# A change to a kernel

A Trainium2 kernel in Tile for eight cores. Each change is traced through the code before it is run; then its result is given, and at the end why.

## The reference

~~~python
import math
import jax, jax.numpy as jnp
from jax import lax
import numpy as np
D_MODEL = 1024
BATCH = 1
SEQ = 256
DEPTH = 1
CHUNK = 64
NORM_EPS = 1e-5
SB_HEADS = 8
SB_HEAD_DIM = 64
SB_WIDTH = SB_HEADS * SB_HEAD_DIM
Q_BLOCK = 128
POOL_WINDOWS = (2, 4, 8, 16)
POOL_GROUPS = len(POOL_WINDOWS)
POOL_GROUP_DIM = 128
POOL_WIDTH = POOL_GROUPS * POOL_GROUP_DIM
MIX_WIDTH = SB_WIDTH + POOL_WIDTH
IN_PROJ_WIDTH = 3 * SB_WIDTH + POOL_WIDTH
N_EXPERTS = 32
TOP_K = 4
D_FF = D_MODEL
SWIGLU_LIMIT = 7.0
SWIGLU_ALPHA = 1.702
EXPERT_BLOCK = 256
kernel_name = "stickbreak_pool_hybrid_moe"
def rms_norm(x, g):
    xf = x.astype(jnp.float32)
    y = xf * lax.rsqrt(jnp.mean(xf * xf, axis=-1, keepdims=True) + NORM_EPS)
    return (y * g.astype(jnp.float32)).astype(x.dtype)
def stick_breaking_attention(q, k, v):
    B, S, H, dh = q.shape
    scale = 1.0 / math.sqrt(dh)
    qh = q.transpose(0, 2, 1, 3).astype(jnp.float32)
    kh = k.transpose(0, 2, 1, 3).astype(jnp.float32)
    vh = v.transpose(0, 2, 1, 3).astype(jnp.float32)
    n_blocks = S // Q_BLOCK
    q_blocks = qh.reshape(B, H, n_blocks, Q_BLOCK, dh).transpose(2, 0, 1, 3, 4)
    starts = jnp.arange(n_blocks, dtype=jnp.int32) * Q_BLOCK
    key_pos = jnp.arange(S, dtype=jnp.int32)[None, :]
    def one_block(args):
        q_blk, t0 = args
        z = jnp.einsum('bhqd,bhkd->bhqk', q_blk, kh) * scale
        qry_pos = t0 + jnp.arange(Q_BLOCK, dtype=jnp.int32)[:, None]
        past = key_pos < qry_pos
        log_keep = jnp.where(past, jax.nn.log_sigmoid(-z), 0.0)
        after = lax.cumsum(log_keep, axis=3, reverse=True) - log_keep
        a = jnp.where(past, jnp.exp(jax.nn.log_sigmoid(z) + after), 0.0)
        return jnp.einsum('bhqk,bhkd->bhqd', a, vh)
    out = lax.map(one_block, (q_blocks, starts))
    out = out.transpose(1, 0, 3, 2, 4).reshape(B, S, H, dh)
    return out.astype(q.dtype)
def multiscale_pool(u, w_pool, pool_scale):
    B, S, _ = u.shape
    p = u.reshape(B, S, POOL_GROUPS, POOL_GROUP_DIM).astype(jnp.float32)
    c0 = jnp.concatenate([jnp.zeros((B, 1, POOL_GROUPS, POOL_GROUP_DIM), jnp.float32),
                          jnp.cumsum(p, axis=1)], axis=1)
    win = jnp.array(POOL_WINDOWS, dtype=jnp.int32)
    t = jnp.arange(S, dtype=jnp.int32)[:, None]
    lo = jnp.maximum(t + 1 - win[None, :], 0)
    cnt = (t + 1 - lo).astype(jnp.float32)
    lower = c0[:, lo, jnp.arange(POOL_GROUPS)[None, :], :]
    mix = (c0[:, 1:] - lower) / cnt[None, :, :, None] - p
    y = jnp.einsum('bsgc,gcd->bsgd', mix, w_pool.astype(jnp.float32))
    y = y * pool_scale.astype(jnp.float32)
    return y.reshape(B, S, POOL_WIDTH).astype(u.dtype)
def expert_ffn(xb, e, w_gate_up, b_gate_up, w_down, b_down):
    gu = xb @ w_gate_up[e] + b_gate_up[e]
    gate = jnp.minimum(gu[:, :D_FF], SWIGLU_LIMIT)
    up = jnp.clip(gu[:, D_FF:], -SWIGLU_LIMIT, SWIGLU_LIMIT)
    h = (up + 1.0) * gate * jax.nn.sigmoid(SWIGLU_ALPHA * gate)
    return h @ w_down[e] + b_down[e]
def moe_ffn(h, w_router, b_router, w_gate_up, b_gate_up, w_down, b_down):
    B, S, D = h.shape
    n_tok = B * S
    xf = h.reshape(n_tok, D)
    logits = (xf @ w_router + b_router).astype(jnp.float32)
    top_val, top_idx = lax.top_k(logits, TOP_K)
    gates = jax.nn.softmax(top_val, axis=-1)
    n_assign = n_tok * TOP_K
    flat_e = top_idx.reshape(-1).astype(jnp.int32)
    flat_tok = jnp.arange(n_assign, dtype=jnp.int32) // TOP_K
    order = jnp.argsort(flat_e)
    se, stok, sgate = flat_e[order], flat_tok[order], gates.reshape(-1)[order]
    counts = jnp.bincount(flat_e, length=N_EXPERTS)
    padded = (counts + EXPERT_BLOCK - 1) // EXPERT_BLOCK * EXPERT_BLOCK
    start = jnp.cumsum(counts) - counts
    pend = jnp.cumsum(padded)
    pstart = pend - padded
    dest = pstart[se] + (jnp.arange(n_assign, dtype=jnp.int32) - start[se])
    n_blocks = -(-n_assign // EXPERT_BLOCK) + N_EXPERTS
    buf = jnp.zeros((n_blocks * EXPERT_BLOCK, D), xf.dtype).at[dest].set(xf[stok])
    block_e = jnp.minimum(
        jnp.searchsorted(pend, jnp.arange(n_blocks, dtype=jnp.int32) * EXPERT_BLOCK, side='right'),
        N_EXPERTS - 1).astype(jnp.int32)
    yb = lax.map(lambda a: expert_ffn(a[0], a[1], w_gate_up, b_gate_up, w_down, b_down),
                 (buf.reshape(n_blocks, EXPERT_BLOCK, D), block_e))
    y_rows = yb.reshape(-1, D)[dest].astype(jnp.float32) * sgate[:, None]
    out = jax.ops.segment_sum(y_rows, stok, num_segments=n_tok)
    return out.reshape(B, S, D).astype(h.dtype)
def setup_float32(seed: int = 0) -> dict:
    key = jax.random.key(0)
    ks = jax.random.split(key, 17)
    f32 = jnp.float32
    nrm = lambda k, shape, s: jax.random.normal(k, shape, f32) * s
    L = DEPTH
    return {
        "x": jax.random.normal(ks[0], (BATCH, SEQ, D_MODEL), f32),
        "norm1_g": 1.0 + nrm(ks[1], (L, D_MODEL), 0.02),
        "w_in": nrm(ks[2], (L, D_MODEL, IN_PROJ_WIDTH), D_MODEL ** -0.5),
        "sb_norm_g": 1.0 + nrm(ks[3], (L, SB_WIDTH), 0.02),
        "w_pool": nrm(ks[4], (L, POOL_GROUPS, POOL_GROUP_DIM, POOL_GROUP_DIM), POOL_GROUP_DIM ** -0.5),
        "pool_scale": 1.0 + nrm(ks[5], (L, POOL_GROUPS, POOL_GROUP_DIM), 0.02),
        "w_out": nrm(ks[6], (L, MIX_WIDTH, D_MODEL), MIX_WIDTH ** -0.5),
        "norm2_g": 1.0 + nrm(ks[7], (L, D_MODEL), 0.02),
        "w_router": nrm(ks[8], (L, D_MODEL, N_EXPERTS), D_MODEL ** -0.5),
        "b_router": nrm(ks[9], (L, N_EXPERTS), 0.01),
        "w_gate_up": nrm(ks[10], (L, N_EXPERTS, D_MODEL, 2 * D_FF), D_MODEL ** -0.5),
        "b_gate_up": nrm(ks[11], (L, N_EXPERTS, 2 * D_FF), 0.02),
        "w_down": nrm(ks[12], (L, N_EXPERTS, D_FF, D_MODEL), D_FF ** -0.5),
        "b_down": nrm(ks[13], (L, N_EXPERTS, D_MODEL), 0.02),
        "final_norm_g": 1.0 + nrm(ks[14], (D_MODEL,), 0.02),
    }
def reference_float32(x, norm1_g, w_in, sb_norm_g, w_pool, pool_scale, w_out, norm2_g,
              w_router, b_router, w_gate_up, b_gate_up, w_down, b_down, final_norm_g):
    B, S, _ = x.shape
    for layer in range(DEPTH):
        h = rms_norm(x, norm1_g[layer])
        proj = h @ w_in[layer]
        q = proj[..., :SB_WIDTH].reshape(B, S, SB_HEADS, SB_HEAD_DIM)
        k = proj[..., SB_WIDTH:2 * SB_WIDTH].reshape(B, S, SB_HEADS, SB_HEAD_DIM)
        v = proj[..., 2 * SB_WIDTH:3 * SB_WIDTH].reshape(B, S, SB_HEADS, SB_HEAD_DIM)
        u = proj[..., 3 * SB_WIDTH:]
        sb = stick_breaking_attention(q, k, v)
        sb = rms_norm(sb, sb_norm_g[layer].reshape(SB_HEADS, SB_HEAD_DIM)).reshape(B, S, SB_WIDTH)
        pool = multiscale_pool(u, w_pool[layer], pool_scale[layer])
        x = x + jnp.concatenate([sb, pool], axis=-1) @ w_out[layer]
        h2 = rms_norm(x, norm2_g[layer])
        x = x + moe_ffn(h2, w_router[layer], b_router[layer], w_gate_up[layer],
                        b_gate_up[layer], w_down[layer], b_down[layer])
    return rms_norm(x, final_norm_g)
_drawn_inputs = setup_float32
def setup_float32(seed=0):
    import zlib
    import numpy as np
    out = dict(_drawn_inputs(seed))
    spreads = {}
    factors = {'b_router': 2.869, 'b_gate_up': 6.653, 'b_down': 7.547, 'final_norm_g': 2.869}
    for name, (base, spread) in spreads.items():
        noise = np.random.default_rng([zlib.crc32(name.encode()), seed]).standard_normal(out[name].shape)
        drawn = base * np.exp(spread * noise) if base else spread * noise
        out[name] = __import__('jax').numpy.asarray(drawn.astype(out[name].dtype))
    for name, factor in factors.items():
        out[name] = (out[name] * factor).astype(out[name].dtype)
    return out
def setup_inputs():
    return {k: jnp.asarray(v).astype(jnp.bfloat16) for k, v in setup_float32(0).items()}
def reference(**inputs):
    out = reference_float32(**{k: v.astype(jnp.float32) for k, v in inputs.items()})
    return jax.tree.map(lambda v: v.astype(jnp.bfloat16), out)
~~~

## The kernel

This version passes the check below. Parts that the changes do not touch are left out, as marked.

~~~python
import numpy as np
import concourse.bass as bass
from concourse import mybir
BF = mybir.dt.bfloat16
F32 = mybir.dt.float32
U32 = mybir.dt.uint32
I32 = mybir.dt.int32
A = mybir.AluOpType
ACTF = mybir.ActivationFunctionType
ALL = ("core_a", "core_b", "hbm")
P = 128
CAP = 64
EPS = 1e-5
SYNC = mybir.DependencyInfo(mybir.DependencyClass.Sync, mybir.DependencyReason.DATA)
def input_shard_spec():
    return {
        "w_gate_up": (None, ALL, None, None),
        "b_gate_up": (None, ALL, None),
        "w_down": (None, ALL, None, None),
        "b_down": (None, ALL, None),
    }
def kernel(tc, ins, outs):
    nc = tc.nc
    with nc.allow_non_contiguous_dma(reason="small strided loads"):
        _body(tc, nc, ins, outs[0])
def _body(tc, nc, ins, out):
    from contextlib import ExitStack
    wtab = nc.inline_tensor(
        np.array([[2.0 ** (c // 2 + 1)] for c in range(8)], dtype=np.float32), name="wtab"
    )
    with ExitStack() as es:
        pers = es.enter_context(tc.sbuf_pool(name="pers", bufs=1))
        wpool = es.enter_context(tc.sbuf_pool(name="wts", bufs=3))
        og = pers.tile([P, 2176], BF, name="og")
        recv1 = og[:].rearrange("p (c n) -> p c n", c=2)
        og8 = og[:, 0:2048].rearrange("p (a n) -> p a n", a=8)
        allh = pers.tile([P, 8, 256], BF, name="allh")
        gk = pers.tile([P, 2, 4], F32, name="gk")
        rv = [pers.tile([P, 2, 256], BF, name=f"rv{q}") for q in range(4)]
        cc = es.enter_context(
            tc.collective(
                replica_groups=[list(range(8))],
                shared_outs=[og[:], allh[:], gk[:]] + [r[:] for r in rv],
                sems=9,
            )
        )
        s_rs, s_h, s_g = cc.sems[0:3]
        s_f = cc.sems[3:5]
        s_q = cc.sems[5:9]
        fs = ExitStack()
        front = fs.enter_context(tc.sbuf_pool(name="front", bufs=1))
        ps = ExitStack()
        psF = ps.enter_context(tc.psum_pool(name="psF", bufs=1))
        x_sb = front.tile([P, 2, 1024], BF, name="x_sb", tag="x4")
        gv = front.tile([8, P], BF, name="gv")
        win = front.tile([P, 8, 320], BF, name="win")
        wwin = front.tile([P, 1], F32, name="wwin")
        wo = front.tile([P, 1024], BF, name="wo")
        wr = front.tile([P, 8, 32], BF, name="wr")
        gv2 = front.tile([8, P], BF, name="gv2")
        gsb16 = front.tile([P, 2], BF, name="gsb16")
        wpl = front.tile([P, 64], BF, name="wpl")
        xq = pers.tile([P, 256], BF, name="xq")
        br = front.tile([32, 32], BF, name="br")
        gq = front.tile([P, 256], BF, name="gq")
# ... lines 66 to 73 stand in the diff
        def wload(dst, src):
            d = load(dst, src)
            if len(wdmas) >= 3:
                tc.add_manual_dep(d.ins, wdmas[-3].ins.name, SYNC, reason="keep the DMA queue short")
# ... lines 78 to 95 stand in the diff
            load(gv2[:], ins["norm2_g"][0].rearrange("(k p) -> k p", p=P))
            load(wr[:], ins["w_router"][0].rearrange("(k p) e -> p k e", p=P))
            yield
            load(
                gsb16[0:64, 0:1],
                ins["sb_norm_g"][0, bass.ds(pid * 64, 64)].rearrange("(p o) -> p o", o=1),
            )
            load(
                gsb16[64:128, 1:2],
                ins["pool_scale"][0].rearrange("g d -> (g d)")[bass.ds(pid * 64, 64)].rearrange("(p o) -> p o", o=1),
            )
            yield
            load(
                wpl[:],
                ins["w_pool"][0].rearrange("g c d -> (g c) d")[bass.ds(grp * 128, 128), bass.ds((pid % 2) * 64, 64)],
            )
            yield
            for q in range(4):
                for c in range(2):
                    load(
                        xq[q * 32 + c * 16 : q * 32 + c * 16 + 16],
                        ins["x"][0, bass.ds(pid * 32, 32), q * 256 : q * 256 + 256].rearrange("(t c) n -> c t n", c=2)[c],
                    )
                yield
            for q in range(4):
                load(gq[q * 32 : q * 32 + 32], rows(ins["norm2_g"][0], q))
            yield
            load(br[:], ins["b_router"][0:1, :].to_broadcast([32, 32]))
            load(bgu[0:4], ins["b_gate_up"][0])
            load(bdn[0:4], ins["b_down"][0])
            yield
            for q in range(4):
                load(gf[q * 32 : q * 32 + 32], rows(ins["final_norm_g"], q))
        more = late_loads()
        wg, wd = [], []
        for e in range(4):
            g = wpool.tile([P, 8, 2048], BF, name="wg")
            d = wpool.tile([P, 8, 1024], BF, name="wd")
            gsrc = ins["w_gate_up"][0, e].rearrange("(k p) n -> p k n", p=P)
            dsrc = ins["w_down"][0, e].rearrange("(k p) n -> p k n", p=P)
            for i in range(8):
                if e < 3:
                    wload(g[:, i], gsrc[:, i])
                else:
                    b, j, hh = i // 4, i // 2 % 2, i % 2
                    o = slice(j * 1024 + hh * 512 + b * 256, j * 1024 + hh * 512 + b * 256 + 256)
                    wload(g[:, :, o], gsrc[:, :, o])
                if e + i > 0:
                    next(more, None)
            for q in (0, 2, 1, 3):
                for ks in [slice(0, 8)] if e < 3 or q < 3 else [slice(0, 4), slice(4, 8)]:
                    wload(d[:, ks, q * 256 : q * 256 + 256], dsrc[:, ks, q * 256 : q * 256 + 256])
                next(more, None)
            wg.append(g)
            wd.append(d)
        dmy = pers.tile([1, 2], F32, name="dmy")
        nc.vector.memset(dmy[:], 0.0)
        nc.scalar.activation(dmy[:, 1:2], dmy[:, 0:1], ACTF.Sigmoid)
        nhalf = pers.tile([P, 1], F32, name="nhalf")
        nc.vector.memset(nhalf[:], -0.5)
        def rsqrt(dst, src, scale, sbuf=False):
# ... lines 157 to 162 stand in the diff
        nc.vector.tensor_copy(d0[:], d0i[:])
        ident = pers.tile([P, P], BF, name="ident")
        nc.vector.tensor_scalar(ident[:], d0[:], 0.0, None, A.is_equal)
        identf = pers.tile([P, P], F32, name="identf")
        nc.vector.tensor_scalar(identf[:], d0[:], 0.0, None, A.is_equal)
        inv = front.tile([P, 384], F32, name="inv")
        nc.vector.memset(inv[:, 128:256], 0.0)
        nc.vector.tensor_scalar(inv[:, 0:128], d0[:], 0.0, None, A.is_ge)
        nc.vector.tensor_scalar(inv[:, 256:384], d0[:], 0.0, None, A.is_ge)
        neg = front.tile([P, 384], BF, name="neg", tag="neg")
        nc.vector.tensor_scalar(neg[:], inv[:], -1e30, None, A.mult)
        dts = front.tile([P, 2, 256], F32, name="dts", tag="aT")
        nc.gpsimd.iota(dts[:], pattern=[[-128, 2], [1, 256]], base=0, channel_multiplier=-1, allow_small_or_imprecise_dtypes=True)
        tp1 = front.tile([P, 256], F32, name="tp1", tag="keep")
        nc.gpsimd.iota(tp1[:], pattern=[[1, 256]], base=1, channel_multiplier=0, allow_small_or_imprecise_dtypes=True)
        iot = pers.tile([P, 64], F32, name="iot")
        nc.gpsimd.iota(iot[:], pattern=[[1, 64]], base=0, channel_multiplier=0, allow_small_or_imprecise_dtypes=True)
        onesb = pers.tile([P, P], BF, name="onesb")
        nc.gpsimd.memset(onesb[:], 1.0)
        lb = pers.tile([P, P], BF, name="lb")
        tmod = front.tile([P, P], I32, name="tmod")
        nc.vector.tensor_scalar(tmod[:], d0i[:], 31, None, A.bitwise_and)
        t16 = front.tile([P, 16], I32, name="t16")
        nc.vector.tensor_scalar(t16[:], d0i[:, 0:16], 15, None, A.bitwise_and)
        sel = pers.tile([P, 2, 32], BF, name="sel")
        self_ = front.tile([P, 2, 32], F32, name="self_")
        bq = pers.tile([P, P], F32, name="bq")
        gT_ps = psF.tile([P, 8], BF, name="gT_ps", tag="b7")
        nc.tensor.transpose(gT_ps[:], gv[:], ident[0:8, 0:8])
        gT = front.tile([P, 8], F32, name="gT")
        nc.vector.tensor_copy(gT[:], gT_ps[:])
        ss1 = front.tile([P, 2], F32, name="ss1")
        junk = front.tile([P, 1024], BF, name="junk", tag="mpool")
        rs1 = front.tile([P, 2], F32, name="rs1")
        nc.scalar.activation(junk[:], x_sb[:, 0], ACTF.Square, accum_out=ss1[:, 0:1])
        hi = front.tile([P, 8, 256], BF, name="hi", tag="hi")
        lo = front.tile([P, 8, 256], BF, name="lo", tag="lo")
        xT_ps = [psF.tile([P, 2, 256], BF, name=f"xT_ps{i}", tag=f"b{i}") for i in range(4)]
        for k in range(8):
            o = xT_ps[k // 2][:, k % 2]
            for c in range(2):
                nc.tensor.transpose(o[:, c * 128 : c * 128 + 128], x_sb[:, c, k * 128 : k * 128 + 128], ident[:])
            nc.scalar.activation(hi[:, k], o, ACTF.Copy, scale=gT[:, k : k + 1])
# ... lines 206 to 211 stand in the diff
            for i, xt in enumerate((hi, lo)):
                nc.tensor.matmul(qk_ps[:], win[:, k, 0:128], xt[:, k], start=k + i == 0, stop=k + i == 8)
            for c in range(2):
                for i, xt in enumerate((hi, lo)):
# ... lines 216 to 228 stand in the diff
        vu = front.tile([P, 2, 192], F32, name="vu")
        for c in range(2):
            nc.scalar.activation(vu[:, c], vu_ps[c][:], ACTF.Copy, scale=rs1[:, c : c + 1])
        z_ps = psF.tile([P, 384], F32, name="z_ps", tag="b0")
        nc.tensor.matmul(z_ps[:], ident[:], neg[:], start=True, stop=False)
        nc.tensor.matmul(z_ps[:, 0:128], qkT[:, 0, 0:128], qkT[:, 1, 0:128], start=False, stop=False)
        nc.tensor.matmul(z_ps[:, 128:384], qkT[:, 0, 128:256], qkT[:, 1, :], start=False, stop=True)
        keep = front.tile([P, 384], F32, name="keep", tag="keep")
# ... lines 237 to 251 stand in the diff
        mp = late[:, 0:256]
        nc.scalar.activation(mp, mp_ps[:], ACTF.Copy, scale=-1.0)
        pk = front.tile([P, 385], F32, name="pk")
# ... lines 255 to 271 stand in the diff
        aT = front.tile([P, 384], F32, name="aT", tag="aT")
        nc.vector.tensor_copy(aT[:], aT_ps[:])
        sb_ps = psF.tile([P, 2, 64], F32, name="sb_ps", tag="b4")
        nc.tensor.matmul(sb_ps[:, 0], aT[:, 0:128], vu[:, 0, 0:64], start=True, stop=True)
        nc.tensor.matmul(sb_ps[:, 1], aT[:, 128:256], vu[:, 0, 0:64], start=True, stop=False)
        nc.tensor.matmul(sb_ps[:, 1], aT[:, 256:384], vu[:, 1, 0:64], start=False, stop=True)
# ... lines 278 to 294 stand in the diff
        nc.tensor.matmul(pl_ps[64:128], wplf[:], mp, start=True, stop=True)
        nc.vector.tensor_scalar(mixT[64:128], pl_ps[64:128], gsc[64:128, 1:2], None, A.mult)
# ... lines 297 to 303 stand in the diff
        for c in range(2):
# ... lines 305 to 314 stand in the diff
        pl2_ps = psF.tile([P, 2, 32], F32, name="pl2_ps", tag="b4")
        for c in range(2):
            nc.tensor.matmul(pl2_ps[:, c], mvf[:, c], vr[:], start=True, stop=True)
        nc.vector.tensor_copy(part[:, :, 1024:1088].bitcast(F32), pl2_ps[:])
        for c in range(2):
            for n in range(2):
                o = psF.tile([P, 512], F32, name="pa_ps", tag=("b0", "b2", "b3", "b5")[c * 2 + n])
                nc.tensor.matmul(o[:], mv[:, c], wo[:, n * 512 : n * 512 + 512], start=True, stop=True)
                if n:
                    nc.scalar.activation(part[:, c, n * 512 : n * 512 + 512], o[:], ACTF.Copy)
                else:
                    nc.vector.tensor_copy(part[:, c, n * 512 : n * 512 + 512], o[:])
        inc = cc.remote_dma_broadcast_einops(recv1.bitcast(F32), part[:].bitcast(F32), remote_sem=s_rs, rearrange="R (S t) c n -> S (R t) c n")
        nc.vector.tensor_scalar(lb[:], d0[:], 0.0, None, A.is_gt)
        nc.vector.memset(self_[:], 0.0)
        for c in range(2):
            nc.vector.tensor_scalar(self_[:, c, c * 16 : c * 16 + 16], t16[:], 0.0, None, A.is_equal)
        nc.vector.tensor_copy(sel[:], self_[:])
        nc.vector.tensor_scalar(bq[:], tmod[:], 0.0, None, A.is_equal)
        brf = front.tile([32, 32], F32, name="brf")
        nc.vector.tensor_copy(brf[:], br[:])
        xqT_ps = psF.tile([P, 2, P], BF, name="xqT_ps", tag="b7")
        for hh in range(2):
            nc.tensor.transpose(xqT_ps[:, hh], xq[:, hh * 128 : hh * 128 + 128], ident[:])
        xqT = late[:, 768:1024].rearrange("p (h n) -> p h n", h=2)
        nc.scalar.activation(xqT, xqT_ps[:], ACTF.Copy)
        lg_ps = psF.tile([32, 32], F32, name="lg_ps", tag="b6")
# ... lines 342 to 362 stand in the diff
        rsqrt(rs2[:], tot_ps[:], 1.0 / 1024)
        h2 = front.tile([P, 256], BF, name="h2")
        nc.vector.scalar_tensor_tensor(h2[:], x2[:], rs2[:], gq[:], A.mult, A.mult)
        inc = cc.remote_dma_broadcast_einops(
            allh[:], h2[:], remote_sem=s_h, repeat="R (a t) n -> S (R t) a n", sizes={"a": 8, "t": 16}
        )
        cc.wait_inc(s_h, inc, acquire=[allh[:]])
        lg = front.tile([32, 32], F32, name="lg")
        nc.vector.scalar_tensor_tensor(lg[:], lg_ps[:], rs2[0:32], brf[:], A.mult, A.add)
        m8 = front.tile([32, 8], F32, name="m8")
        nc.vector.max(m8[:], lg[:])
        ix = front.tile([32, 8], U32, name="ix")
        nc.vector.max_index(ix[:], m8[:], lg[:])
        nm = front.tile([32, 1], F32, name="nm")
        nc.vector.tensor_scalar(nm[:], m8[:, 0:1], -1.0, None, A.mult)
        ex = front.tile([32, 4], F32, name="ex")
        en = front.tile([32, 4], F32, name="en")
        sm = front.tile([32, 1], F32, name="sm")
        nc.scalar.activation(en[:], m8[:, 0:4], ACTF.Sigmoid, bias=m8[:, 0:1], scale=-1.0)
        nc.scalar.activation(ex[:], m8[:, 0:4], ACTF.Sigmoid, bias=nm[:])
        ixf = front.tile([32, 8], F32, name="ixf")
        nc.vector.tensor_copy(ixf[:], ix[:])
        t3 = front.tile([32, 32, 4], F32, name="t3", tag="neg")
        nc.vector.tensor_tensor(
            t3[:], iot[0:32, 0:32].unsqueeze(2).to_broadcast([32, 32, 4]), ixf[:, 0:4].unsqueeze(1).to_broadcast([32, 32, 4]), A.is_equal
        )
        nc.vector.reciprocal(en[:], en[:])
        nc.vector.tensor_tensor(ex[:], ex[:], en[:], A.mult)
        nc.vector.tensor_reduce(sm[:], ex[:], axis=mybir.AxisListType.X, op=A.add)
        nc.vector.reciprocal(sm[:], sm[:])
        nc.vector.tensor_scalar(ex[:], ex[:], sm[:], None, A.mult)
        nc.vector.tensor_tensor(t3[:], t3[:], ex[:].unsqueeze(1).to_broadcast([32, 32, 4]), A.mult)
        gl = front.tile([32, 32], F32, name="gl")
        nc.vector.tensor_reduce(gl[:], t3[:], axis=mybir.AxisListType.X, op=A.add)
        inc = cc.remote_dma_broadcast_einops(
            gk[:], gl[:], remote_sem=s_g, rearrange="R (c t) (S e) -> S (R t) c e", sizes={"c": 2, "S": 8}
        )
        cc.wait_inc(s_g, inc, acquire=[gk[:]])
        oh = pers.tile([P, 4, 64], BF, name="oh")
        nc.gpsimd.memset(oh[:], 1.0)
        nc.gpsimd.affine_select(
            out=oh[:], in_=oh[:], pattern=[[-1, 4], [0, 64]], compare_op=A.is_equal, fill=0.0, base=0, channel_multiplier=1
        )
        ps.close()
        fs.close()
        moe = es.enter_context(tc.sbuf_pool(name="moe", bufs=1))
        ps = ExitStack()
        psC = ps.enter_context(tc.psum_pool(name="psC", bufs=1))
        mk = moe.tile([P, 2, 4], F32, name="mk")
        mkb = moe.tile([P, 2, 4], BF, name="mkb")
        nc.vector.tensor_scalar(mk[:], gk[:], 0.0, None, A.is_gt)
        nc.vector.tensor_copy(mkb[:], mk[:])
        pos_ps = psC.tile([P, 2, 4], F32, name="pos_ps")
        nc.tensor.matmul(pos_ps[:, 0], lb[:], mkb[:, 0], start=True, stop=True)
        nc.tensor.matmul(pos_ps[:, 1], lb[:], mkb[:, 1], start=True, stop=False)
        nc.tensor.matmul(pos_ps[:, 1], onesb[:], mkb[:, 0], start=False, stop=True)
        posm = moe.tile([P, 2, 4], F32, name="posm")
        nc.vector.scalar_tensor_tensor(posm[:], pos_ps[:], 1.0, mk[:], A.add, A.mult)
        nc.vector.tensor_scalar(posm[:], posm[:], -1.0, None, A.add)
        eq = moe.tile([P, 2, 4, 64], BF, name="eq")
        for c in range(2):
            nc.vector.tensor_tensor(
                eq[:, c], iot[:].unsqueeze(1).to_broadcast([P, 4, 64]), posm[:, c].unsqueeze(2).to_broadcast([P, 4, 64]), A.is_equal
            )
        gb = moe.tile([P, 2, 4], BF, name="gb")
        nc.vector.tensor_copy(gb[:], gk[:])
        pg = moe.tile([P, 2, 4, 2, 64], BF, name="pg")
        for c in range(2):
            for dup in range(2):
                nc.gpsimd.tensor_tensor(
                    pg[:, c, :, dup], eq[:, c], gb[:, c].unsqueeze(2).to_broadcast([P, 4, 64]), A.mult
                )
        xg = moe.tile([P, 8, 256], BF, name="xg")
        for i in range(4):
            xg_ps = psC.tile([P, 2, 256], F32, name=f"xg_ps{i}")
            for hh in range(2):
                for c in range(2):
                    nc.tensor.matmul(
                        xg_ps[:, hh], allh[:, i * 2 + c, hh * 128 : hh * 128 + 128], eq[:, c].rearrange("p e s -> p (e s)"),
                        start=c == 0, stop=c == 1,
                    )
            if i % 2:
                nc.scalar.activation(xg[:, 2 * i : 2 * i + 2], xg_ps[:], ACTF.Copy)
# ... lines 446 to 448 left out
        for e in range(4):
            for c in range(2):
                nc.tensor.transpose(pgt_ps[:, e, c], pg[:, c, e].rearrange("p a s -> p (a s)"), ident[:])
# ... lines 452 to 458 left out
        def combine(e, q, ys):
            for c in range(2):
                for dh in range(2):
                    nc.tensor.matmul(
                        cmb[q // 2][dh][:, q % 2, c], pgt[dh * 64 : dh * 64 + 64, e, c], ys[dh * 64 : dh * 64 + 64],
                        start=e == 0 and c + q % 2 == 0, stop=e == 3, tile_position=(dh * 64, 0), skip_group_check=True,
                    )
        def gate_up(e, out, j, hh, o, n):
            a = j * 1024 + hh * 512 + o
            tp = (0, hh * 64)
            yield lambda: nc.tensor.matmul(out, oh[:, e], bgu[:, a : a + n], start=True, stop=False, tile_position=tp)
            for k in range(8):
                yield lambda: nc.tensor.matmul(
                    out, xg[:, k, e * 64 : e * 64 + 64], wg[e][:, k, a : a + n], start=False, stop=k == 7, tile_position=tp
                )
        def down(e, out, qs, dh):
            tp = (0, dh * 64)
            wdv = wd[e][:].rearrange("p k (q h n) -> p k q h n", q=4, h=2)
            bdv = bdn[:].rearrange("p (q h n) -> p q h n", q=4, h=2)
            yield lambda: nc.tensor.matmul(out, oh[:, e], bdv[:, qs, dh], start=True, stop=False, tile_position=tp)
            for f in range(8):
                hh, j = f // 4, f % 4
                yield lambda: nc.tensor.matmul(
                    out, ht[:, j, hh * 64 : hh * 64 + 64], wdv[:, f, qs, dh], start=False, stop=f == 7, tile_position=tp
# ... lines 483 to 487 left out
        for e in range(4):
# ... lines 489 to 496 left out
            def act(gs, gp, up_):
                nc.vector.tensor_scalar(gt[:, gs], gp, 7.0, None, A.min)
                nc.scalar.activation(sg[:, gs], gt[:, gs], ACTF.Sigmoid, scale=1.702)
                nc.gpsimd.tensor_tensor(gt[:, gs], gt[:, gs], sg[:, gs], A.mult)
                nc.vector.tensor_scalar(up[:, gs], up_, 7.0, -7.0, A.min, A.max)
                nc.vector.scalar_tensor_tensor(ha[:, gs], up[:, gs], 1.0, gt[:, gs], A.add, A.mult)
                js = range(gs.start // 128, gs.stop // 128)
                for j in js:
                    nc.tensor.transpose(ht_ps[:, j], ha[:, j * 128 : j * 128 + 128], ident[:])
                nc.scalar.activation(ht[:, js.start : js.stop], ht_ps[:, js.start : js.stop], ACTF.Copy)
            if e < 3:
                together(*[gate_up(e, (guA, guB)[j][hh * 64 : hh * 64 + 64], j, hh, 0, 512) for j in range(2) for hh in range(2)])
# ... lines 509 to 516 left out
            for b, g in enumerate((guA, guB)):
                for j in range(2):
                    together(
                        *[gate_up(e, g[hh * 64 : hh * 64 + 64, j * 256 : j * 256 + 256], j, hh, b * 256, 256) for hh in range(2)]
# ... lines 521 to 523 left out
            for q in range(4):
                nc.tensor.matmul(
                    xo_ps[q * 32 : q * 32 + 32], identf[:, q * 32 : q * 32 + 32], x2[:], start=True, stop=False, tile_position=(0, q * 32)
                )
            for i, q in enumerate((0, 2, 1, 3)):
# ... lines 529 to 535 left out
                nc.scalar.activation(cb[:, :, 1], cmb[q // 2][1][:, q % 2], ACTF.Copy)
# ... lines 537 to 543 left out
        for q in (0, 2, 1, 3):
            r = slice(q * 32, q * 32 + 32)
            for c in range(2):
                nc.tensor.matmul(xo_ps[r], sel[:, c], rv[q][:, c], start=False, stop=c == 1, tile_position=(0, q * 32))
            nc.scalar.activation(jk[r], xo_ps[r], ACTF.Square, accum_out=ssf[r])
# ... lines 549 to 551 left out
        rsqrt(rsf[:], totf[:], 1.0 / 1024)
        oo = moe.tile([P, 256], BF, name="oo")
        nc.vector.scalar_tensor_tensor(oo[:], xo_ps[:], rsf[:], gf[:], A.mult, A.mult)
# ... lines 555 to 568 left out
~~~

## The check

Each version is built for the chip and then run in the instruction-level simulator with its race detector on. The run must end, and the outputs must be finite and agree with the reference within bounds. A version can fail by a data race, a semaphore race, a deadlock, NaN or inf, wrong values, a read of memory that it has not written, or a refusal by the build. The simulator fills memory that was never written with NaN and refuses most reads of bytes that still belong to an earlier tile. Tile gives a tile its slot at its first write; tiles of one tag take their slots in the order in which the code first writes them, while other ready work may be reordered; a deadlock over slots is found when the kernel is built. The race detector takes semaphore waits and drains, with what follows from them, as order. Queue order serves between TensorE's matmuls and transposes, except in the row-tile case below; on another engine it does not order a compute instruction's write after an earlier compute instruction's read, whatever the distance. It also counts as data races, when nothing orders them, two engines on one PSUM bank and 32-partition quadrant, reads included; two matmuls from different row tiles of one tiling mode into one bank and quadrant; and two Pool instructions in which different Q7 cores both read or both write the same 16 partitions, the cores being counted from each operand's start partition. A wait on an engine's compute instruction covers its earlier compute instructions. Most reads of SBUF or PSUM bytes last written under another tensor's name are refused, padding included.

## Change 1, to the kernel above

~~~diff
--- before.py
+++ after.py
@@ -66,8 +66,6 @@
         gf = pers.tile([P, 256], BF, name="gf")
         bgu = pers.tile([P, 2048], BF, name="bgu")
         bdn = pers.tile([P, 1024], BF, name="bdn")
-        nc.gpsimd.memset(bgu[:], 0.0)
-        nc.gpsimd.memset(bdn[:], 0.0)
         wdmas = []
         def load(dst, src):
             return tc.keep_in_program_order(nc.sync.dma_start(out=dst, in_=src))
@@ -78,18 +76,19 @@
             wdmas.append(d)
         def rows(g, q):
             return g[q * 256 : q * 256 + 256].rearrange("(o n) -> o n", o=1).to_broadcast([32, 256])
+        pid_a = nc.scalar.partition_id()
+        pid = nc.sync.partition_id()
+        grp = pid // 2
         xv = ins["x"][0].rearrange("(c p) d -> p c d", p=P)
         for c in range(2):
             load(x_sb[:, c], xv[:, c])
         load(gv[:], ins["norm1_g"][0].rearrange("(k p) -> k p", p=P))
-        pid = nc.sync.partition_id()
-        grp = pid // 2
+        load(wwin[:], wtab[bass.ds(pid, 1), :].to_broadcast([P, 1]))
         wiv = ins["w_in"][0].rearrange("(k p) n -> p k n", p=P)
         for j in range(3):
-            load(win[:, :, 64 * j : 64 * j + 64], wiv[:, :, bass.ds(pid * 64 + 512 * j, 64)])
-        load(win[:, :, 192:320], wiv[:, :, bass.ds(grp * 128 + 1536, 128)])
+            nc.scalar.dma_start(out=win[:, :, 64 * j : 64 * j + 64], in_=wiv[:, :, bass.ds(pid_a * 64 + 512 * j, 64)])
+        nc.scalar.dma_start(out=win[:, :, 192:320], in_=wiv[:, :, bass.ds((pid_a // 2) * 128 + 1536, 128)])
         def late_loads():
-            load(wwin[:], wtab[bass.ds(pid, 1), :].to_broadcast([P, 1]))
             load(wo[0:64], ins["w_out"][0, bass.ds(pid * 64, 64), :])
             yield
             load(wo[64:128], ins["w_out"][0, bass.ds(pid * 64 + 512, 64), :])
@@ -157,6 +156,11 @@
             eng = nc.gpsimd if sbuf else nc.vector
             eng.tensor_scalar(dst, src, scale, EPS, A.mult, A.add)
             nc.gpsimd.tensor_tensor(dst, dst, nhalf[:].to_broadcast(list(dst.shape)), A.pow)
+        warm = front.tile([P, 512], BF, name="warm", tag="mpool")
+        nc.vector.memset(warm[:], 0.0)
+        wm_ps = psF.tile([P, 512], F32, name="wm_ps", tag="b4")
+        for i in range(7):
+            nc.tensor.matmul(wm_ps[:], warm[:, 0:128], warm[:], start=True, stop=True)
         d0i = front.tile([P, P], I32, name="d0i", tag="d0i")
         nc.gpsimd.iota(d0i[:], pattern=[[1, P]], base=0, channel_multiplier=-1)
         d0 = front.tile([P, P], F32, name="d0")
@@ -206,6 +210,24 @@
             nc.vector.scalar_tensor_tensor(lo[:, k], o, gT[:, k : k + 1], hi[:, k], A.mult, A.subtract)
         nc.scalar.activation(junk[:], x_sb[:, 1], ACTF.Square, accum_out=ss1[:, 1:2])
         rsqrt(rs1[:], ss1[:], 1.0 / 1024, True)
+        tc.keep_in_program_order(nc.gpsimd.memset(bgu[:], 0.0))
+        nc.gpsimd.memset(bdn[:], 0.0)
+        rr_ps = psF.tile([P, 256], F32, name="rr_ps", tag="b7")
+        for c in range(2):
+            nc.tensor.matmul(
+                rr_ps[:, c * 128 : c * 128 + 128], rs1[:, c : c + 1].to_broadcast([P, P]), identf[:], start=True, stop=True
+            )
+        rr = front.tile([P, 256], F32, name="rr", tag="rr")
+        nc.scalar.activation(rr[:], rr_ps[:], ACTF.Copy)
+        icnt = front.tile([P, 256], F32, name="icnt", tag="qkT")
+        nc.vector.tensor_scalar(icnt[:], tp1[:], wwin[:], None, A.min)
+        nc.vector.reciprocal(icnt[:], icnt[:])
+        mpool = front.tile([P, 2, 256], F32, name="mpool", tag="mpool")
+        late = front.tile([P, 1024], F32, name="late", tag="lo")
+        nc.vector.tensor_scalar(mpool[:], dts[:], wwin[:], None, A.is_lt)
+        nc.vector.scalar_tensor_tensor(mpool[:], dts[:], 0.0, mpool[:], A.is_ge, A.mult)
+        nc.vector.tensor_tensor(mpool[:], mpool[:], icnt[:].unsqueeze(1).to_broadcast([P, 2, 256]), A.mult)
+        nc.vector.scalar_tensor_tensor(mpool[:], dts[:], 0.0, mpool[:], A.is_equal, A.subtract)
         qk_ps = psF.tile([P, 256], F32, name="qk_ps", tag="b4")
         vu_ps = [psF.tile([P, 192], F32, name=f"vu_ps{c}", tag=f"b{5 + c}") for c in range(2)]
         for k in range(8):
@@ -216,13 +238,6 @@
                     nc.tensor.matmul(
                         vu_ps[c][:], xt[:, k, c * 128 : c * 128 + 128], win[:, k, 128:320], start=k + i == 0, stop=k + i == 8
                     )
-        rr_ps = psF.tile([P, 256], F32, name="rr_ps", tag="b7")
-        for c in range(2):
-            nc.tensor.matmul(
-                rr_ps[:, c * 128 : c * 128 + 128], rs1[:, c : c + 1].to_broadcast([P, P]), identf[:], start=True, stop=True
-            )
-        rr = front.tile([P, 256], F32, name="rr", tag="rr")
-        nc.scalar.activation(rr[:], rr_ps[:], ACTF.Copy)
         qkT = front.tile([64, 2, 256], F32, name="qkT", tag="qkT")
         nc.vector.tensor_tensor(qkT[:, 0], qk_ps[0:64], rr[0:64], A.mult)
         nc.vector.tensor_tensor(qkT[:, 1], qk_ps[64:128], rr[64:128], A.mult)
@@ -237,15 +252,15 @@
         beta = front.tile([P, 384], F32, name="beta", tag="beta")
         nc.scalar.activation(keep[:], z_ps[:], ACTF.Sigmoid, scale=-0.125)
         nc.scalar.activation(beta[:], z_ps[:], ACTF.Sigmoid, scale=0.125)
-        icnt = front.tile([P, 256], F32, name="icnt", tag="rr")
-        nc.vector.tensor_scalar(icnt[:], tp1[:], wwin[:], None, A.min)
-        nc.vector.reciprocal(icnt[:], icnt[:])
-        mpool = front.tile([P, 2, 256], F32, name="mpool", tag="mpool")
-        late = front.tile([P, 1024], F32, name="late", tag="lo")
-        nc.vector.tensor_scalar(mpool[:], dts[:], wwin[:], None, A.is_lt)
-        nc.vector.scalar_tensor_tensor(mpool[:], dts[:], 0.0, mpool[:], A.is_ge, A.mult)
-        nc.vector.tensor_tensor(mpool[:], mpool[:], icnt[:].unsqueeze(1).to_broadcast([P, 2, 256]), A.mult)
-        nc.vector.scalar_tensor_tensor(mpool[:], dts[:], 0.0, mpool[:], A.is_equal, A.subtract)
+        g2T_ps = psF.tile([P, 8], BF, name="g2T_ps", tag="b7")
+        nc.tensor.transpose(g2T_ps[:], gv2[:], ident[0:8, 0:8])
+        g2T = front.tile([P, 8], F32, name="g2T")
+        nc.scalar.activation(g2T[:], g2T_ps[:], ACTF.Copy)
+        wrf = front.tile([P, 8, 32], F32, name="wrf", tag="qkT")
+        nc.gpsimd.tensor_tensor(wrf[:], wr[:], g2T[:].unsqueeze(2).to_broadcast([P, 8, 32]), A.mult)
+        woT_ps = psF.tile([P, 8, P], BF, name="woT_ps", tag="b2")
+        for k in range(8):
+            nc.tensor.transpose(woT_ps[:, k], wo[:, k * 128 : k * 128 + 128], ident[:])
         mp_ps = psF.tile([P, 256], F32, name="mp_ps", tag="b1")
         for sc in range(2):
             nc.tensor.matmul(mp_ps[:], vu[:, sc, 64:192], mpool[:, sc], start=sc == 0, stop=sc == 1)
@@ -255,17 +270,6 @@
         nc.gpsimd.memset(pk[:, 384:385], 1.0)
         nc.vector.tensor_tensor_scan(pk[:, 383::-1], keep[:, ::-1], inv[:, ::-1], 1.0, A.mult, A.max)
         nc.vector.tensor_tensor(beta[:], beta[:], pk[:, 1:385], A.mult)
-        g2T_ps = psF.tile([P, 8], BF, name="g2T_ps", tag="b7")
-        nc.tensor.transpose(g2T_ps[:], gv2[:], ident[0:8, 0:8])
-        g2T = front.tile([P, 8], F32, name="g2T")
-        nc.scalar.activation(g2T[:], g2T_ps[:], ACTF.Copy)
-        wrf = front.tile([P, 8, 32], F32, name="wrf", tag="qkT")
-        nc.gpsimd.tensor_tensor(wrf[:], wr[:], g2T[:].unsqueeze(2).to_broadcast([P, 8, 32]), A.mult)
-        woT_ps = psF.tile([P, 8, P], BF, name="woT_ps", tag="b2")
-        for k in range(8):
-            nc.tensor.transpose(woT_ps[:, k], wo[:, k * 128 : k * 128 + 128], ident[:])
-        woT = front.tile([P, 8, P], F32, name="woT", tag="hi")
-        nc.scalar.activation(woT[:], woT_ps[:], ACTF.Copy)
         aT_ps = psF.tile([P, 384], F32, name="aT_ps", tag="b3")
         for i in range(3):
             nc.tensor.transpose(aT_ps[:, i * 128 : i * 128 + 128], beta[:, i * 128 : i * 128 + 128], identf[:])
@@ -278,17 +282,22 @@
         sbT_ps = psF.tile([64, 256], F32, name="sbT_ps", tag="b5")
         nc.tensor.matmul(sbT_ps[:], vu[:, 0, 0:64], aT[:, 0:256], start=True, stop=False)
         nc.tensor.matmul(sbT_ps[:, 128:256], vu[:, 1, 0:64], aT[:, 256:384], start=False, stop=True)
-        ssb = front.tile([P, 2], F32, name="ssb")
-        rsb = front.tile([P, 2], F32, name="rsb")
-        jk2 = front.tile([P, 2, 64], F32, name="jk2", tag="d0i")
-        for c in range(2):
-            nc.scalar.activation(jk2[:, c], sb_ps[:, c], ACTF.Square, accum_out=ssb[:, c : c + 1])
-        rsqrt(rsb[:], ssb[:], 1.0 / 64, True)
+        woT = front.tile([P, 8, P], F32, name="woT", tag="hi")
+        tc.keep_in_program_order(nc.scalar.activation(woT[:, 0:4], woT_ps[:, 0:4], ACTF.Copy))
         gsc = front.tile([P, 2], F32, name="gsc")
         nc.vector.tensor_copy(gsc[0:64, 0:1], gsb16[0:64, 0:1])
         nc.vector.tensor_copy(gsc[64:128, 1:2], gsb16[64:128, 1:2])
         wplf = front.tile([P, 64], F32, name="wplf")
         nc.vector.tensor_copy(wplf[:], wpl[:])
+        sbg = late[0:64, 512:768]
+        ssb = front.tile([P, 2], F32, name="ssb")
+        rsb = front.tile([P, 2], F32, name="rsb")
+        jk2 = front.tile([P, 2, 64], F32, name="jk2", tag="d0i")
+        for c in range(2):
+            nc.scalar.activation(jk2[:, c], sb_ps[:, c], ACTF.Square, accum_out=ssb[:, c : c + 1])
+        rsqrt(rsb[:], ssb[:], 1.0 / 64, True)
+        nc.scalar.activation(sbg, sbT_ps[:], ACTF.Copy, scale=gsc[0:64, 0:1])
+        nc.scalar.activation(woT[:, 4:8], woT_ps[:, 4:8], ACTF.Copy)
         mixT = late[:, 256:512]
         mixb = front.tile([P, 256], BF, name="mixb")
         pl_ps = psF.tile([P, 256], F32, name="pl_ps", tag="b1")
@@ -297,7 +306,9 @@
         nc.scalar.activation(mixb[64:128], mixT[64:128], ACTF.Copy)
         v_ps = psF.tile([P, 32], F32, name="v_ps", tag="b2")
         for k in range(8):
-            nc.tensor.matmul(v_ps[:], woT[:, k], wrf[:, k], start=k == 0, stop=k == 7)
+            mm = nc.tensor.matmul(v_ps[:], woT[:, k], wrf[:, k], start=k == 0, stop=k == 7)
+            if k == 0:
+                tc.keep_in_program_order(mm)
         vr = front.tile([P, 32], F32, name="vr")
         nc.scalar.activation(vr[:], v_ps[:], ACTF.Copy)
         rb_ps = psF.tile([64, 256], F32, name="rb_ps", tag="b7")
@@ -305,10 +316,8 @@
             nc.tensor.matmul(
                 rb_ps[:, c * 128 : c * 128 + 128], rsb[:, c : c + 1].to_broadcast([P, 64]), identf[:], start=True, stop=True
             )
-        rb = late[0:64, 512:768]
-        nc.vector.tensor_copy(rb, rb_ps[:])
-        nc.vector.scalar_tensor_tensor(mixT[0:64], sbT_ps[:], gsc[0:64, 0:1], rb, A.mult, A.mult)
-        nc.scalar.activation(mixb[0:64], mixT[0:64], ACTF.Copy)
+        nc.vector.tensor_tensor(mixb[0:64], sbg, rb_ps[:], A.mult)
+        nc.vector.tensor_tensor(mixT[0:64], sbg, rb_ps[:], A.mult)
         part = front.tile([P, 2, 1088], BF, name="part", tag="x4")
         mv = mixb[:].rearrange("m (p c) -> m c p", c=2)
         mvf = mixT.rearrange("m (p c) -> m c p", c=2)
@@ -342,21 +351,25 @@
         for k in range(8):
             q, hh = k // 2, k % 2
             nc.tensor.matmul(lg_ps[:], xqT[:, hh, q * 32 : q * 32 + 32], wrf[:, k], start=k == 0, stop=False)
+        x2_ps = psF.tile([P, 256], F32, name="x2_ps", tag="b1")
+        for q in range(4):
+            nc.tensor.matmul(
+                x2_ps[q * 32 : q * 32 + 32], ident[:, q * 32 : q * 32 + 32], xq[:], start=True, stop=False, tile_position=(0, q * 32)
+            )
         cc.wait_inc(s_rs, inc, acquire=[og[:]])
-        x2_ps = psF.tile([P, 256], F32, name="x2_ps", tag="b1")
         for q in range(4):
             for c in range(2):
                 nc.tensor.matmul(
                     x2_ps[q * 32 : q * 32 + 32], sel[:, c], recv1[:, c, q * 256 : q * 256 + 256],
-                    start=c == 0, stop=c == 1, tile_position=(0, q * 32),
+                    start=False, stop=c == 1, tile_position=(0, q * 32),
                 )
         for c in range(2):
             nc.tensor.matmul(lg_ps[:], self_[:, c], recv1[:, c, 1024:1088].bitcast(F32), start=False, stop=c == 1)
         x2 = pers.tile([P, 256], F32, name="x2")
-        nc.vector.tensor_tensor(x2[:], x2_ps[:], xq[:], A.add)
+        nc.vector.tensor_copy(x2[:], x2_ps[:])
         ss2 = front.tile([P, 1], F32, name="ss2")
         jk3 = front.tile([P, 256], BF, name="jk3", tag="mpool")
-        nc.scalar.activation(jk3[:], x2[:], ACTF.Square, accum_out=ss2[:])
+        nc.scalar.activation(jk3[:], x2_ps[:], ACTF.Square, accum_out=ss2[:])
         tot_ps = psF.tile([P, 1], F32, name="tot_ps", tag="b7")
         nc.tensor.matmul(tot_ps[:], bq[:], ss2[:], start=True, stop=True)
         rs2 = front.tile([P, 1], F32, name="rs2")
~~~

### Trace

1. Hunks, in order.
 - Early `nc.gpsimd.memset(bgu[:], 0.0)` and its `bdn` twin are removed.
 - `pid_a` is new on the scalar engine. The `wwin` load moves out of `late_loads`, and the four `win` loads move to the scalar queue.
 - `warm` (tag mpool), `wm_ps` (tag b4) and seven matmuls are added.
 - After `rsqrt(rs1...)`: the two memsets reappear, the first under `keep_in_program_order`. `rr_ps` (b7), `rr`, `icnt` (now tag qkT), `mpool` and the naming of `late` (tag lo) move up.
 - The old `rr` and `icnt`/`mpool` places are emptied. g2T, wrf and woT_ps (b2) move ahead of `mp_ps`.
 - `woT` is copied in two halves, the first kept in order. `sbg` takes late[0:64, 512:768].
 - The first `v_ps` matmul is kept in order; `rb` is dropped, and `mixb`/`mixT` come from `sbg` and `rb_ps`.
 - `x2_ps` (b1) gets xq through `ident` before the wait; `x2` becomes a copy, and Square reads PSUM.

2. Startup loads. `wwin` is loaded in whole, [128,1], before the `is_lt` and `min` that read it. `win` columns 0:64, 64:128, 128:192 and 192:320 are all written by the scalar queue, using `pid_a*64 + 512*j` and `(pid_a//2)*128 + 1536`, the same numbers as before. The values come from a register on the queue that issues the DMAs. The matmuls depend on `win` through the tile. This closes.

3. The memsets. Who else writes `bgu` and `bdn`, and where in program order? The writers are `load(bgu[0:4], ins["b_gate_up"][0])` and `load(bdn[0:4], ins["b_down"][0])` inside the generator `late_loads`. Its yields are: after wo[0:64] (1), after wr (2), after gsb16 (3), after wpl (4), after each of four xq pairs (5 to 8), after gq (9), after br, bgu and bdn (10). So the tenth `next(more, None)` issues them.
 The weight loop calls `next` when `e + i > 0`: for e=0 that is i=1..7, seven calls, and then one per q, four calls, eleven in all. The tenth call is at the third q of e=0. A last check is e=3: by then the generator is spent. Both bias loads are therefore recorded before `dmy` is even allocated.

4. Where do the new memsets stand? They come after `rsqrt(rs1[:], ss1[:], 1.0 / 1024, True)`, which follows the weight loop, the iotas and the xT transposes. They are thus later in program order than the bias loads. Each names the whole tile, `bgu[:]` and `bdn[:]`, all 128 partitions, rows 0:4 included. The dependency is write after write: the memset must follow the load's completion. That ordering avoids a race, and it also makes the memset's zeros final.
 Before the change the memsets preceded the loads, so rows 0:4 kept the biases and rows 4:128 kept zeros.

5. Does anything rewrite rows 0:4 afterwards? The printed lines hold no later write to either tile; the generator runs its load once. The readers are `nc.tensor.matmul(out, oh[:, e], bgu[:, a : a + n], start=True ...)` and `oh[:, e], bdv[:, qs, dh]`. `oh` picks row e, for e=0..3. Every one of those rows is now 0.0, so gate-up starts from 0 and down starts from 0. No NaN arises, since all rows are written.

6. How large is the loss? `b_gate_up` is 0.02 * 6.653, about 0.133 per element, against a pre-activation near 1. `b_down` is 0.02 * 7.547, about 0.151, mixed by four gates that sum to 1, so roughly 0.08 or more per element of x. The residual x is of order 1 and a little above; the final norm multiplies by about 2.87. The expert outputs also change through the missing gate and up bias, including inside the sigmoid. An error of several percent of the output's spread, on every token, is well above bf16 rounding. The bounds of the check are not printed, but this is a dropped term of the reference.

7. Could the new order hang? The bias load stands on the sync queue within e=0's loads. The first wait for a recycled slot is at e=3 (`bufs=3`), later on that queue, so the memset's wait can be met. If `keep_in_program_order` chained every marked instruction over all engines, the marked memset would stand behind e=3's loads, which need e=0's gate_up to finish, which needs the memset. The printed lines do not show its scope. Its use on single instructions of Pool, ScalarE and TensorE fits an order per engine, under which there is no cycle. This remains a small open chance.

8. SBUF tags. mpool order: `warm`, `junk` (both Square uses), `mpool`, `jk3`; each is last used before the next first write. qkT: `icnt` is last read by the `A.mult` into `mpool`, then `qkT`, whose z matmuls precede `wrf`. keep: `tp1` is read by `icnt` before `keep`. aT: `dts` is read before `aT`. lo: `late` is only named early; its first write is the `mp` activation, after the qk and vu matmuls read `lo`. hi: `woT` is written after those same matmuls. These close.

9. PSUM tags. b4: `wm_ps`, `qk_ps`, `sb_ps`, `pl2_ps`; `wm_ps` has no reader. b7: `gT_ps`, `rr_ps`, `g2T_ps`, `rb_ps`, `xqT_ps`, `tot_ps`, in code order. b2: `woT_ps` is emptied by both half copies before `v_ps`. `warm` is zeroed before the warm matmuls, 512 fp32 columns being one bank.

10. New operands. `mixb[0:64]` multiplies `sbg` (SBUF) with `rb_ps` (one PSUM input), which VectorE may do by the Trainium skill's PSUM page. `sbg` is written from `sbT_ps` with `gsc[0:64, 0:1]`, set just above.

11. `x2_ps`. Four `start=True` matmuls clear one quadrant each, with tile positions (0, q*32): one row tile, four column tiles. The Trainium skill's PSUM page says the clear is per bank and quadrant, so no quadrant loses another's sum. The later `start=False` ones add recv1. `x2` copy and Square both read that bank, and Tile serialises two engines on a bank. Values match the former add of xq.

12. Weighing. The zeroing of bias rows 0:4 after their load is certain on every schedule, since the write-after-write order is enforced. The numbers stay finite and lose both expert biases. The kept-order scope is only a possibility for a hang at build. The forecast is wrong values.

Verdict before the run: it gives wrong values (chance of passing: 4 in 100).

### Result

The version gave wrong values.

~~~text
AssertionError: relative error 8.004469e-02 > 2e-2
assert 0.08004468901204903 < 0.02
~~~

## Trying a fix

Steps 4 to 6 found it: both memsets, now recorded after the loads into `bgu[0:4]` and `bdn[0:4]`, zero the biases, which fits the relative error 0.08004469 against 2e-2. Moving those loads behind the memsets, on the scalar queue, avoids waiting behind e=3's weight loads on sync.

~~~diff
--- before.py
+++ after.py
@@ -121,6 +121,4 @@
             yield
             load(br[:], ins["b_router"][0:1, :].to_broadcast([32, 32]))
-            load(bgu[0:4], ins["b_gate_up"][0])
-            load(bdn[0:4], ins["b_down"][0])
             yield
             for q in range(4):
@@ -213,4 +211,6 @@
         tc.keep_in_program_order(nc.gpsimd.memset(bgu[:], 0.0))
         nc.gpsimd.memset(bdn[:], 0.0)
+        nc.scalar.dma_start(out=bgu[0:4], in_=ins["b_gate_up"][0])
+        nc.scalar.dma_start(out=bdn[0:4], in_=ins["b_down"][0])
         rr_ps = psF.tile([P, 256], F32, name="rr_ps", tag="b7")
         for c in range(2):
~~~

Each memset now precedes its load, so rows 0:4 end with the biases and rows 4:128 with zeros before any expert matmul. The scalar queue waits for Pool memsets that need no later ScalarE result, and not for e=3's recycled slots. No tile or byte is added. The small new risk is a different instruction order around the kept instructions, or a numerical fault that the missing biases hid; a pass is likely. Chance of passing: 88 in 100.

The patched version passed the check.

The pass confirms that the biases survive once their loads follow the memsets; the patched version was not run on a chip. It cures the fault and keeps the late memsets. It gives up issuing the two bias loads early on the sync queue, within e=0's weight loads: they now wait for the memsets and take places on the scalar queue. The two loads were tested only together.

## Why change 1 failed

The deciding rule comes from the code and Tile's tracking: of two writes to the same bytes, the later one in program order stands. Ordering them removes a race but does not choose the value that is wanted. Before the change both memsets stood right after `bdn` was allocated, ahead of `late_loads`, so the bias loads came last on rows 0:4. A chip would be harmed too (not run): the program itself zeroes the biases.

The trace in hindsight. The forecast was right. Steps 3 and 4 decided it, and both hold: the tenth `next(more, None)`, at the third q of e=0, issues both bias loads, well ahead of the memsets. Step 5's zero rows follow.

Step 3's list of yields is complete: the second hunk ends with the load of `wo[64:128]`, and the next printed line is the load of `gv2`, so no yield is hidden between them. The loop makes 47 calls, far more than the ten needed.

The result settles step 7's doubt: the build found no deadlock. Step 6's size was an estimate; the pass of the patched version shows that the lost biases were what put the error over the bound.

To carry over. When a memset of a whole tile is moved, find every other write into that tile whose values are still needed, partial loads included, and check that the memset still comes first in program order; Tile's ordering removes the race but lets the later zeros stand.
